# A change to a kernel

A Trainium2 kernel in raw Bass. Each change is traced through the code before it is run; then its result is given, and at the end why.

## The inputs

From the reference program:

~~~python
D_MODEL = 1024
BATCH = 1
SEQ = 512
DEPTH = 2
CHUNK = 64
N_META = 16
BLOCK = 128
HEAD_DIM = 64
ROPE_THETA = 10000.0
RMS_EPS = 1e-6
NEG_INF = -1e30
SWA_HEADS = 8
SWA_KV_HEADS = 2
SWA_GROUP = SWA_HEADS // SWA_KV_HEADS
SWA_WINDOW = 128
SWA_WINDOW_CHUNKS = SWA_WINDOW // CHUNK
FOX_HEADS = 8
N_BRANCHES = 2
Q_A = SWA_HEADS * HEAD_DIM
KV_A = SWA_KV_HEADS * HEAD_DIM
QKV_B = FOX_HEADS * HEAD_DIM
SPLIT_SIZES = (Q_A, KV_A, KV_A, QKV_B, QKV_B, QKV_B, FOX_HEADS, N_BRANCHES * D_MODEL)
N_IN = Q_A + 2 * KV_A + 3 * QKV_B + FOX_HEADS + N_BRANCHES * D_MODEL
N_GROUPS = 4
EXPERTS_PER_GROUP = 8
N_EXPERTS = N_GROUPS * EXPERTS_PER_GROUP
TOP_K = 2
EXPERT_FF = 512
MOE_BLOCK = 128
kernel_name = 'hybrid_swa_sink_fox_hmoe_stream'
_drawn_inputs = setup_inputs
def setup_inputs(seed: int = 0) -> dict:
    key = jax.random.key(seed)
    ks = jax.random.split(key, 20)
    f32 = jnp.float32
    D = D_MODEL
    nrm = lambda k, shape, scale: jax.random.normal(k, shape, f32) * scale
    return {
        'x': nrm(ks[0], (BATCH, SEQ, D), 1.0),
        'meta_tokens': nrm(ks[1], (N_META, D), 1.0),
        'norm1_g': 1.0 + nrm(ks[2], (DEPTH, D), 0.02),
        'w_in': nrm(ks[3], (DEPTH, D, N_IN), D ** -0.5),
        'qk_gain': 1.0 + nrm(ks[4], (DEPTH, 4, HEAD_DIM), 0.02),
        'attn_sinks': nrm(ks[5], (DEPTH, SWA_HEADS), 0.5),
        'b_forget': jnp.linspace(1.0, 6.0, FOX_HEADS, dtype=f32)[None, :] + nrm(ks[6], (DEPTH, FOX_HEADS), 0.1),
        'b_merge': nrm(ks[7], (DEPTH, N_BRANCHES * D), 0.02),
        'w_o_swa': nrm(ks[8], (DEPTH, Q_A, D), Q_A ** -0.5),
        'w_o_fox': nrm(ks[9], (DEPTH, QKV_B, D), QKV_B ** -0.5),
        'w_out': nrm(ks[10], (DEPTH, D, D), D ** -0.5),
        'norm2_g': 1.0 + nrm(ks[11], (DEPTH, D), 0.02),
        'w_router_group': nrm(ks[12], (DEPTH, D, N_GROUPS), D ** -0.5),
        'b_router_group': nrm(ks[13], (DEPTH, N_GROUPS), 0.01),
        'w_router_expert': nrm(ks[14], (DEPTH, D, N_EXPERTS), D ** -0.5),
        'b_router_expert': nrm(ks[15], (DEPTH, N_EXPERTS), 0.01),
        'w_exp_gate': nrm(ks[16], (DEPTH, N_EXPERTS, D, EXPERT_FF), D ** -0.5),
        'w_exp_up': nrm(ks[17], (DEPTH, N_EXPERTS, D, EXPERT_FF), D ** -0.5),
        'w_exp_down': nrm(ks[18], (DEPTH, N_EXPERTS, EXPERT_FF, D), EXPERT_FF ** -0.5),
    }
def setup_inputs(seed=0):
    import zlib
    import numpy as np
    out = dict(_drawn_inputs(seed))
    spreads = {}
    factors = {'qk_gain': 2.881,
     'attn_sinks': 64.0,
     'b_merge': 4.521,
     'b_router_group': 3.441,
     'b_router_expert': 3.485}
    for name, (base, spread) in spreads.items():
        noise = np.random.default_rng([zlib.crc32(name.encode()), seed]).standard_normal(out[name].shape)
        drawn = base * np.exp(spread * noise) if base else spread * noise
        out[name] = __import__('jax').numpy.asarray(drawn.astype(out[name].dtype))
    for name, factor in factors.items():
        out[name] = (out[name] * factor).astype(out[name].dtype)
    return out
~~~

## The kernel

This version passes the check below. Parts that the changes do not touch are left out, as marked.

~~~python
from contextlib import ExitStack
import concourse.bass as bass
import numpy as np
from concourse import mybir
F32 = mybir.dt.float32
BF16 = mybir.dt.bfloat16
I32 = mybir.dt.int32
U32 = mybir.dt.uint32
ALU = mybir.AluOpType
ACT = mybir.ActivationFunctionType
AX = mybir.AxisListType.X
P = 128
D = 1024
SEQ = 512
META = 16
POS = SEQ + META
DEPTH = 2
HD = 64
HEADS = 8
KV = 2
CHUNK = 64
NT = SEQ // P
TILES = NT + 1
KC = D // P
# ... lines 25 to 28 left out
W_KV = HEADS * HD
W_QB = W_KV + 2 * KV * HD
# ... lines 31 to 37 left out
FF = 512
FC = FF // P
PAIRS = EXPERTS // 2
CAP = 64
ROUNDS = -(-POS // CAP)
TAB = ROUNDS * P * PAIRS
NOWHERE = 1 << 20
# ... lines 45 to 50 stand in the diff
    def put(name, a):
        a = np.asarray(a, np.float32)
        full = np.zeros((P, a.shape[1]), np.float32)
        full[:a.shape[0]] = a
        at = sum(c.shape[1] for c in cols)
        CONST[name] = (at, a.shape[1])
        cols.append(full)
# ... lines 58 to 66 left out
    inv = np.power(np.float32(THETA), -np.arange(0, HD, 2, dtype=np.float32) / np.float32(HD)).astype(np.float32)
    cos, sin = np.zeros((P, TILES, HD), np.float32), np.zeros((P, TILES, HD), np.float32)
# ... lines 69 to 79 left out
    return np.concatenate(cols, 1)
NCONST = constants().shape[1]
def attention_plan():
    units = [(j, br, h) for j in [NT] + list(range(NT)) for br in (0, 1) for h in range(HEADS)]
    steps, turns, pvs = [], [], 0
    for v in range(len(units) + 6):
        st = {"score": v if v < len(units) else None, "turn": [], "pv": [], "norm": None, "oturn": None}
        if 0 <= v - 2 < len(units):
            j, br, h = units[v - 2]
            if br == 0:
# ... lines 90 to 99 left out
            for n, s in enumerate(sets):
                st["turn"].append(len(turns))
                turns.append({"unit": v - 2, "blocks": s, "first": n == 0, "last": n == len(sets) - 1, "o": None})
        if 0 <= v - 3 < len(units):
            st["pv"] = [n for n, t in enumerate(turns) if t["unit"] == v - 3]
        if 0 <= v - 4 < len(units) and units[v - 4][2] == HEADS - 1:
            st["norm"] = v - 4
        if 0 <= v - 5 < len(units) and units[v - 5][2] == HEADS - 1:
# ... lines 108 to 113 stand in the diff
            turns[n]["pv_count"] = pvs
    return units, steps, turns
def trunk_kernel(nc, x, meta_tokens, norm1_g, w_in, qk_gain, attn_sinks, b_forget, b_merge, w_o_swa, w_o_fox, w_out,
                 norm2_g, w_router_group, b_router_group, w_router_expert, b_router_expert,
                 w_exp_gate, w_exp_up, w_exp_down, const, out):
    ctx = ExitStack()
    with ctx:
        def sb(name, shape, dt=F32):
            return ctx.enter_context(nc.sbuf_tensor(name, shape, dt))
        def sem(name):
            s = ctx.enter_context(nc.semaphore(name))
            sems.append(s)
            return s
        sems = []
        t_dram = nc.dram_tensor("t_rows", (POS, D), F32, kind="Internal").ap()
# ... lines 129 to 135 left out
        cosv = C("cos").rearrange("p (t d) -> p t d", d=HD)
        sinv = C("sin").rearrange("p (t d) -> p t d", d=HD)
# ... lines 138 to 142 left out
        SLOT = 4096
        wslot = [sb(f"wslot{s}", [P, SLOT]) for s in range(6)]
        h = sb("h", [P, TILES, D])
        xT = sb("xT", [P, KC, POS])
        gainb = sb("gainb", [P, D])
        wr = sb("wr", [P, KC, GROUPS + EXPERTS])
        rbias = sb("rbias", [P, GROUPS + EXPERTS])
        hgain = sb("hgain", [P, 4, HD])
        sinks = sb("sinks", [P, HEADS])
        fbias = sb("fbias", [P, HEADS])
        gbias_rows = sb("gbias_rows", [2 * KC, P])
        gbias = sb("gbias", [P, 2 * KC])
        halfneg = sb("halfneg", [P, HEADS])
        small = sb("small", [P, 160])
        qaT = sb("qaT", [P, 4, POS])
        qbT = sb("qbT", [P, 4, POS])
        arena = sb("arena", [P, 4 * POS + TILES * 512])
        kbT = arena[:, 0:4 * POS].rearrange("p (c n) -> p c n", c=4)
        vb = arena[:, 4 * POS:4 * POS + TILES * 512].rearrange("p (t n) -> p t n", t=TILES)
        vbf = arena[:, 4 * POS:4 * POS + TILES * 512]
        mrgT = arena[:, 0:KC * POS].rearrange("p (c n) -> p c n", c=KC)
        kaT = sb("kaT", [P, KV, POS])
        va = sb("va", [P, TILES, KV * HD])
        work = sb("work", [P, 3104])
# ... lines 167 to 172 left out
        kaf = kaT[:, :, :].rearrange("p c n -> p (c n)")
        xn = [qaf[:, 0:D], qaf[:, D:2 * D], kaf[:, 0:D], work[:, 0:D], work[:, 1700:1700 + D]]
        xsq = qbf[:, 0:D]
        sq, qn1, qn2, rot = (work[:, 512 * k:512 * (k + 1)] for k in range(4))
        qnb = work[:, 2048:3072].rearrange("p (b n) -> p b n", b=2)
        PA = work[:, 0:512].rearrange("p (b n) -> p b n", b=2)
# ... lines 179 to 185 stand in the diff
        sg = arena[:, 2048:2560]
        hh = arena[:, 2560:3072]
        hT = arena[:, 3072:3584].rearrange("p (c n) -> p c n", c=FC)
        ysb = arena[:, 3584:4608]
        ss, rstd = small[:, 0:8], small[:, 8:16]
        hss, hr = small[:, 16:24], small[:, 24:32]
        stat = sb("stat", [P, 3, 80])
        mx, nm, rs = stat[:, 0, :], stat[:, 1, :], stat[:, 2, :]
        esk, den, rden = small[:, 32:40], small[:, 40:48], small[:, 48:56]
# ... lines 195 to 199 left out
        nc3 = sb("nc3", [3 * HEADS, POS], BF16)
        pickb = sb("pickb", [3 * HEADS, HEADS], BF16)
        ps = ctx.enter_context(nc.psum_tensor("ps", [P, 8, 512], F32))
# ... lines 203 to 208 left out
        w_gates = [[sem(f"w_gates{k}_{br}") for br in range(2)] for k in range(4)]
        w_oa, w_ob = sem("w_oa"), sem("w_ob")
        w_o = [sem(f"w_o{k}") for k in range(2)]
# ... lines 212 to 224 left out
        s_prj = sem("s_prj")
# ... lines 226 to 237 left out
        s_S = sem("s_S")
        s_nm = sem("s_nm")
        s_P = sem("s_P")
        s_T = sem("s_T")
        s_Te = [sem(f"s_Te{b}") for b in range(2)]
        s_PV = sem("s_PV")
# ... lines 244 to 250 stand in the diff
        s_res = sem("s_res")
        s_lg = sem("s_lg")
        s_M = sem("s_M")
        s_rank = sem("s_rank")
        s_exl = sem("s_exl")
        s_exd = sem("s_exd")
# ... lines 257 to 281 left out
        def y_tile(i, a):
            if i == NT:
                return arena[0:META, a * D:(a + 1) * D]
            return wslot[4 + i // 2][:, (2 * (i % 2) + a) * D:(2 * (i % 2) + a + 1) * D]
# ... lines 286 to 293 left out
        class Own:
            def __init__(self, eng, s):
                self.eng, self.s, self.n = eng, s, 0
            def link(self, ins):
                self.n += 1
                ins.then_inc(self.s, 1)
                self.eng.wait_ge(self.s, self.n)
# ... lines 301 to 320 left out
        units, steps, turns = attention_plan()
        last_turn = {t["unit"]: n for n, t in enumerate(turns) if t["unit"] is not None}
        oturn_of = {t["o"] // HEADS: n for n, t in enumerate(turns) if t["o"] is not None}
        def block_of(v):
            return v // HEADS
# ... lines 326 to 328 left out
        def keys_of(v):
            j, br, _ = units[v]
            if j == NT:
                return META
            return (COL[j] + P if br else (CHUNK if j else META) + P)
        def score_in(v):
            j, br, _ = units[v]
            at = 512 * (2 + 2 * (v % 2)) + (512 - META if br else 0)
            return psf[0:ROWS[j], at:at + keys_of(v)]
        def prob(v):
            return (PF if units[v][1] else PA)[:, v % 2, :]
        def prob_out(v):
            j, br, _ = units[v]
            n = keys_of(v)
            at = 0 if br else (P - META if j == NT else 2 * P - n)
            return prob(v)[0:ROWS[j], at:at + n]
        def evacuate(eng, copy, n):
            t, b = turns[n], n % 2
            src = ps[:, b, :].rearrange("p (c n) -> p c n", c=4)
            if t["o"] is not None:
                j, br, _ = units[t["o"]]
                return copy((qaT, qbT)[br][:, :, COL[j]:COL[j] + ROWS[j]], src[:, :, 0:ROWS[j]])
            r, nk, nb = ROWS[units[t["unit"]][0]], t["blocks"][0][1], len(t["blocks"])
            before = [m for m in range(n % 2, n, 2) if turns[m]["o"] is None]
            if before:
                eng.wait_ge(s_PV, turns[before[-1]]["pv_count"])
# ... lines 355 to 360 stand in the diff
            n = int(np.prod(shape))
            at = r_n[0]
            r_n[0] += n
            assert r_n[0] <= 2 * D - D + 64
            v = rbuf[:, at:at + n]
            if dt != F32:
                v = v.bitcast(dt)
            names = "abc"[:len(shape)]
            if len(shape) == 1:
                return v
            return v.rearrange("p (" + " ".join(names) + ") -> p " + " ".join(names),
                               **{k: n_ for k, n_ in zip(names[1:], shape[1:])})
# ... lines 373 to 385 left out
        work_M = work[:, 1056:1056 + 2 * TILES * EXPERTS].rearrange("p (a t n) -> p a t n", a=2, t=TILES)
        work_R = work[:, 1376:1376 + 2 * TILES * EXPERTS].rearrange("p (a t n) -> p a t n", a=2, t=TILES)
        def layer(l):
# ... lines 389 to 392 left out
            def load_expert(sp, w, e, s):
                src = w[bass.ds(l, 1), e]
                if w is w_exp_down:
                    sp.dma_start(wslot[s][:, :].rearrange("p (c n) -> p c n", c=FC),
                                 src.rearrange("a b (c p) n -> p (a b c) n", p=P)).then_inc(loaded[s], 16)
                else:
                    sp.dma_start(wslot[s][:, :], src.rearrange("a b (p c) n -> p (a b c n)", p=P)).then_inc(loaded[s], 16)
# ... lines 400 to 404 left out
            def experts_pool(pool):
                token_bound = pool.to_reg(POS - 1)
# ... lines 407 to 416 left out
                def scatter(i, first):
                    if not first:
                        pool.wait_ge(e_scat, 16 * i)
                    pool.tensor_copy(gcol[:, :], tabs[:, slice(0, 1) if first else bass.ds(i, 1), 2:3].bitcast(F32)).then_inc(e_st, 1)
# ... lines 421 to 439 left out
            def experts_tensor(pe):
                def turn_tokens():
                    for c in range(KC):
                        last = pe.transpose(ps[:, 6 + c // 4, (c % 4) * P:(c % 4 + 1) * P], xg[:, c::KC], ident)
                    last.then_inc(e_xgT, 1)
                pe.wait_ge(e_gath, 16)
                turn_tokens()
                with pe.Fori(0, PAIRS) as i:
                    pe.wait_ge(e_xT, 2 * (i + 1))
                    for bank, pair in ((0, (3, 0)), (1, (4, 1))):
# ... lines 450 to 452 left out
                        for c in range(KC):
                            for par, w in ((0, wa), (1, wb)):
                                last = pe.matmul(ps[CAP * par:CAP * (par + 1), bank, :],
                                                 xgT[:, c, CAP * par:CAP * (par + 1)], w[:, c, :],
                                                 start=(c == 0), stop=(c == KC - 1))
                                if c == KC - 1:
                                    last.then_inc(freed[pair[par]], 1)
                    pe.wait_ge(e_h, i + 1)
                    for c in range(FC):
                        last = pe.transpose(ps[:, 4, c * P:(c + 1) * P], hh[:, c * P:(c + 1) * P], ident)
                    last.then_inc(e_hT, 1)
# ... lines 464 to 467 left out
                    for half in range(2):
                        for c in range(FC):
                            for par, s in ((0, 5), (1, 2)):
                                w = wslot[s][:, :].rearrange("p (c n) -> p c n", c=FC)
                                last = pe.matmul(ps[CAP * par:CAP * (par + 1), 2 + half, :],
# ... lines 473 to 475 left out
                                if half == 1 and c == FC - 1:
                                    last.then_inc(freed[s], 1)
                    pe.wait_ge(e_gath, 16 * (i + 2))
                    turn_tokens()
            def experts_scalar(act):
                def tokens_out(i):
                    act.wait_ge(e_xgT, i)
                    for k in range(2):
                        act.copy(xgT[:, 4 * k:4 * k + 4, :].rearrange("p c n -> p (c n)"), ps[:, 6 + k, :]).then_inc(e_xT, 1)
# ... lines 485 to 490 left out
            def experts_vector(dve):
                with dve.Fori(0, PAIRS) as i:
                    dve.wait_ge(e_sg, i + 1)
                    dve.wait_ge(freed[1], i + 1)
                    dve.tensor_tensor(hh, sg, ps[:, 1, :], ALU.mult).then_inc(e_h, 1)
# ... lines 496 to 499 left out
                    for half in range(2):
                        dve.tensor_scalar(ysb[:, half * 512:(half + 1) * 512], ps[:, 2 + half, :], gcol[:, 0:1], None,
                                          ALU.mult).then_inc(e_y, 1)
# ... lines 503 to 505 left out
            with nc.Block() as block:
                @block.sync
                def _(sp):
                    w3 = w_in[bass.ds(l, 1)].rearrange("a (p c) n -> p (a c) n", p=P)
                    wo_a = L(w_o_swa).rearrange("a (c p) n -> p (a c) n", p=P)
                    wo_b = L(w_o_fox).rearrange("a (c p) n -> p (a c) n", p=P)
                    wo = L(w_out).rearrange("a (c p) n -> p (a c) n", p=P)
                    def view(s, c):
                        return wslot[s][:, :].rearrange("p (c n) -> p c n", c=c)
                    def load_y(i):
                        for a in range(2):
                            at = (a * TILES + i) * P
                            sp.dma_start(y_tile(i, a), y_dram[at:at + ROWS[i], :]).then_inc(y_in[i], 16)
# ... lines 519 to 521 left out
                    kvf = wslot[0][:, 0:KC * 264].rearrange("p (c n) -> p c n", c=KC)
                    with sp.If(l > 0):
                        for i in range(1, TILES):
                            load_y(i)
                    sp.dma_start(kvf[:, :, 0:256], w3[:, :, W_KV:W_QB]).then_inc(w_qkv[0], 16)
                    sp.dma_start(kvf[:, :, 256:264], w3[:, :, W_F:W_G]).then_inc(w_f, 16)
                    for c, at in ((1, 0), (2, W_QB), (3, W_KB), (4, W_VB)):
                        if c == 4:
                            sp.wait_ge(s_h, TILES)
                        sp.dma_start(view(c, KC), w3[:, :, at:at + 512]).then_inc(w_qkv[c], 16)
# ... lines 532 to 539 stand in the diff
                        for br in range(2):
# ... lines 541 to 552 stand in the diff
                                sp.dma_start(t_dram[P * k:P * k + ROWS[k], :], xn[k][0:ROWS[k], :]).then_inc(s_tst, 16)
                            continue
                        w, par, _ = next(o for o in ORDER if o[2] == s)
                        sp.wait_ge(*free[s])
                        load_expert(sp, w, slice(par, par + 1), s)
                    experts_sync(sp)
                @block.gpsimd
                def _(pool):
                    own = Own(pool, p_own)
                    with nc.allow_non_contiguous_dma("small parameters"):
                        pool.dma_start(hgain[:, :, :].rearrange("p k n -> p (k n)"),
                                       L(qk_gain).rearrange("a k n -> a (k n)").broadcast_to((P, 4 * HD))).then_inc(s_par, 16)
# ... lines 565 to 573 left out
                    def rsqrt_of_mean(dst, src, n):
                        own.link(pool.tensor_scalar(dst, src, 1.0 / n, EPS, ALU.mult, ALU.add))
                        return pool.tensor_tensor(dst, dst, halfneg[0:dst.shape[0], 0:dst.shape[1]], ALU.pow)
                    def norms(q):
                        for k in range(TILES):
                            r = ROWS[k]
# ... lines 580 to 586 left out
                    for u in range(4 * TILES):
                        c, i = divmod(u, TILES)
                        n = KV if c == 0 else HEADS
                        pool.wait_ge(s_hss, u + 1)
                        rsqrt_of_mean(hr[0:ROWS[i], 0:n], hss[0:ROWS[i], 0:n], HD).then_inc(s_hr, 1)
                    norms(1)
                    pool.wait_ge(s_ent, 1)
                    for a in range(2):
                        for i in range(TILES):
                            r = ROWS[i]
# ... lines 597 to 605 left out
                def _(act):
# ... lines 607 to 615 left out
                    def turned_out(q):
                        for k in range(TILES):
                            r = ROWS[k]
# ... lines 619 to 622 left out
                            for half in range(2):
                                act.wait_ge(s_tp, 2 * (TILES * q + k) + half + 1)
                                src = ps[:, 2 * q + half, :].rearrange("p (c n) -> p c n", c=4)[:, :, 0:r]
                                act.copy(xT[:, 4 * half:4 * half + 4, COL[k]:COL[k] + r], src).then_inc(s_xT, 1)
                    turned_out(0)
                    def head_out(u):
                        c, i = divmod(u, TILES)
                        r = ROWS[i]
# ... lines 631 to 634 left out
                        act.copy(dst[:, 0:n, COL[i]:COL[i] + r], src).then_inc(s_qTe, 1)
                    for u in range(4 * TILES):
                        c, i = divmod(u, TILES)
                        r, n = ROWS[i], (P if c == 0 else 512)
                        act.wait_ge(s_prj, u + 1)
# ... lines 640 to 642 left out
                        if u == TILES:
                            act.wait_ge(s_fz, 1)
                            act.activation(frg[:, 2], frg[:, 1], ACT.Exp, scale=-1.0).then_inc(s_fe, 1)
# ... lines 646 to 649 left out
                    head_out(4 * TILES - 2)
                    head_out(4 * TILES - 1)
                    act.wait_ge(s_gb, 1)
                    act.copy(gbias[:, :], ps[:, 7, 0:2 * KC]).then_inc(s_gbe, 1)
                    def turn_out(n):
                        t = turns[n]
                        b = n % 2
                        act.wait_ge(s_T, n + 1)
                        evacuate(act, act.copy, n).then_inc(s_Te[b], 1)
                    for v, st in enumerate(steps):
                        if st["score"] is not None:
                            j, br, hd = units[v]
                            r = ROWS[j]
                            act.wait_ge(s_nm, v + 1)
                            if hd >= 2:
                                act.wait_ge(s_T, last_turn[v - 2] + 1)
                            elif v >= 16:
                                act.wait_ge(s_T, last_turn[v - 16 + 6] + 1)
                            act.activation(prob_out(v), score_in(v), ACT.Exp, bias=nm[0:r, v:v + 1],
                                           accum_out=rs[0:r, v:v + 1]).then_inc(s_P, 1)
                        if st["norm"] is not None and units[st["norm"]][1] == 0:
                            n = block_of(st["norm"]) // 2
                            j = units[st["norm"]][0]
                            act.wait_ge(s_skin, n + 1)
                            act.activation(esk[0:ROWS[j], :], den[0:ROWS[j], :], ACT.Exp).then_inc(s_esk, 1)
# ... lines 675 to 687 stand in the diff
                    act.activation(r_dg, r_dg, ACT.Exp).then_inc(s_exd, 1)
                    act.wait_ge(s_exl, 2)
                    act.activation(r_d, r_d, ACT.Exp).then_inc(s_exd, 1)
                    experts_scalar(act)
                @block.tensor
                def _(pe):
                    def turn_norm(q, k):
                        r = ROWS[k]
                        pe.wait_ge(s_xn, TILES * q + k + 1)
                        for half in range(2):
                            n = 2 * k + half
                            if n >= 2:
                                pe.wait_ge(s_xT, 2 * TILES * q + n - 1)
                            for c in range(4):
                                last = pe.transpose(ps[:, 2 * q + half, c * P:c * P + r],
                                                    xn[k][0:r, 4 * half + c::KC], ident[0:r, 0:r])
                            last.then_inc(s_tp, 1)
                    for k in range(TILES):
                        turn_norm(0, k)
                    def turn_heads(u):
                        c, i = divmod(u, TILES)
                        r = ROWS[i]
# ... lines 710 to 712 left out
                        for k in range(KV if c == 0 else 4):
                            last = pe.transpose(ps[:, u % 2, k * P:k * P + r], qnb[0:r, u % 2, k * P:(k + 1) * P],
                                                ident[0:r, 0:r])
                        last.then_inc(s_qT, 1)
                    for c in range(CHUNKS):
                        n = 264 if c == 0 else 512
                        s = c
                        w = wslot[s][:, 0:KC * n].rearrange("p (c n) -> p c n", c=KC)
# ... lines 721 to 723 left out
                        for i in range(TILES):
                            u = c * TILES + i
                            r = ROWS[i]
# ... lines 727 to 729 left out
                            for k in range(KC):
                                last = pe.matmul(ps[0:r, 2 + u % 3, 0:n], xT[:, k, COL[i]:COL[i] + r], w[:, k, :],
                                                 start=(k == 0), stop=(k == KC - 1))
                            last.then_inc(s_prj, 1)
# ... lines 734 to 739 left out
                    for j in range(NT):
# ... lines 741 to 743 left out
                        last = pe.matmul(cps[:, j, :], upto, lf[:, j, :], start=False, stop=True)
                    last.then_inc(s_c, 1)
                    pe.wait_ge(s_par, 16 * 8)
                    pe.transpose(ps[:, 7, 0:2 * KC], gbias_rows[:, :], ident[0:2 * KC, 0:2 * KC]).then_inc(s_gb, 1)
# ... lines 748 to 756 left out
                    def score(v):
                        j, br, hd = units[v]
# ... lines 759 to 761 left out
                        part = slice(HD * (hd % 2), HD * (hd % 2) + HD)
                        b = 2 + 2 * (v % 2)
                        if br == 0:
                            q = qaT[part, hd // 2, COL[j]:COL[j] + r]
                            g = hd // (HEADS // KV)
# ... lines 767 to 772 left out
                        q = qbT[part, hd // 2, COL[j]:COL[j] + r]
                        k = kbT[part, hd // 2, :]
                        pk = pickb[:, hd:hd + 1].broadcast_to((3 * HEADS, r))
                        own_ = META if j == NT else P
                        pe.matmul(ps[0:r, b, 512 - META:512], q, k[:, 0:META], start=True, stop=False)
                        last = pe.matmul(ps[0:r, b, 512 - META:512], pk, nc3[:, 0:META], start=False, stop=(j != NT))
# ... lines 779 to 786 left out
                    def turn(n):
                        t = turns[n]
                        b = n % 2
                        if n >= 2:
                            pe.wait_ge(s_Te[b], n // 2)
                        if t["o"] is not None:
                            r = ROWS[units[t["o"]][0]]
                            pe.wait_ge(s_on, block_of(t["o"]) + 1)
                            for c in range(4):
                                last = pe.transpose(ps[:, b, c * P:c * P + r], osb[0:r, c * P:(c + 1) * P], ident[0:r, 0:r])
                            last.then_inc(s_T, 1)
                            return
                        v = t["unit"]
                        r = ROWS[units[v][0]]
                        pe.wait_ge(s_P, v + 1)
                        src = prob(v)
                        for k, (at, n_k, _) in enumerate(t["blocks"]):
                            last = pe.transpose(ps[0:n_k, b, k * P:k * P + r], src[0:r, at:at + n_k], ident[0:r, 0:r])
                        last.then_inc(s_T, 1)
                    def times_v(n):
                        t = turns[n]
                        b = n % 2
# ... lines 809 to 859 stand in the diff
                        pe.wait_ge(s_xT, 2 * (TILES + k + 1))
                        for c in range(KC):
                            last = pe.matmul(ps[0:r, 4, 36 * k:36 * (k + 1)], xT[:, c, COL[k]:COL[k] + r], wr[:, c, :],
                                             start=(c == 0), stop=(c == KC - 1))
                        last.then_inc(s_lg, 1)
                    pe.wait_ge(s_mrg, 2 * KC)
                    for n in range(2):
                        pe.wait_ge(w_o[n], 16)
                    for i in range(TILES):
                        r = ROWS[i]
                        for half in range(2):
                            xu = 2 * i + half
# ... lines 872 to 878 stand in the diff
                            last.then_inc(s_wo, 1)
                        if i:
                            normed_and_routed(i - 1)
                    normed_and_routed(TILES - 1)
                    pe.wait_ge(s_M, 1)
                    for i in range(TILES):
                        r = ROWS[i]
# ... lines 886 to 888 left out
                    for i in range(TILES):
                        r = ROWS[i]
                        last = pe.matmul(ps[:, 5, 160:192], onesb[0:r, :], Mb[0:r, i, :], start=(i == 0), stop=(i == NT))
                    last.then_inc(s_rank, 1)
                    experts_tensor(pe)
                @block.vector
                def _(dve):
                    own = Own(dve, d_own)
                    link = own.link
                    def norm(q, k):
                        r = ROWS[k]
                        dve.wait_ge(s_rstd, TILES * q + k + 1)
                        dve.scalar_tensor_tensor(out=xn[k][0:r, :], in0=h[0:r, k, :], scalar=rstd[0:r, k:k + 1],
                                                 in1=gainb[0:r, :], op0=ALU.mult, op1=ALU.mult).then_inc(s_xn, 1)
                    for k in range(TILES):
                        with dve.If(l > 0):
                            dve.wait_ge(y_in[k], 32)
                            for a in range(2):
                                dve.tensor_tensor(h[0:ROWS[k], k, :], h[0:ROWS[k], k, :], y_tile(k, a),
# ... lines 908 to 912 left out
                        if k:
                            norm(0, k - 1)
                    norm(0, TILES - 1)
                    dve.wait_ge(s_par, 16 * 8)
                    for k in (0, 2):
                        link(dve.tensor_scalar(hgain[:, k, :], hgain[:, k, :], HD ** -0.5, None, ALU.mult))
                    link(dve.memset(frg[:, :, :, :], 0.0))
                    for u in range(CHUNKS * TILES):
                        c, i = divmod(u, TILES)
                        r = ROWS[i]
                        bank = ps[0:r, 2 + u % 3, :]
                        if c == CHUNKS - 1:
                            dve.wait_ge(s_prj, u + 1)
                            dve.tensor_copy(vb[0:r, i, :], bank).then_inc(s_prjfree, 1)
# ... lines 927 to 938 left out
                        dve.tensor_tensor(y1, bank[:, 0:n].rearrange("p (h d) -> p h d", d=HD),
                                          hr[0:r, 0:nh].unsqueeze(2).broadcast_to((r, nh, HD)), ALU.mult).then_inc(s_prjfree, 1)
# ... lines 941 to 946 left out
                        if c >= 2:
                            dve.tensor_tensor(dst.rearrange("p (h d) -> p h d", d=HD), y1, gb, ALU.mult).then_inc(s_qn, 1)
                            continue
                        link(dve.tensor_tensor(y2, y1, gb, ALU.mult))
                        link(dve.tensor_tensor(y1, y2, cosv[0:r, i, :].unsqueeze(1).broadcast_to((r, nh, HD)), ALU.mult))
                        sc = rot[0:r, 0:n].rearrange("p (h d) -> p h d", d=HD)
                        for a, b in ((0, 32), (32, 0)):
                            ins = dve.tensor_tensor(sc[:, :, a:a + 32], y2[:, :, b:b + 32],
                                                    sinv[0:r, i, a:a + 32].unsqueeze(1).broadcast_to((r, nh, 32)), ALU.mult)
                            link(ins)
                        if c == 0:
                            d4 = dst[:, 0:256].rearrange("p (h t d) -> p h t d", t=2, d=HD)
                            dve.tensor_tensor(d4, y1.unsqueeze(2).broadcast_to((r, nh, 2, HD)),
                                              sc.unsqueeze(2).broadcast_to((r, nh, 2, HD)), ALU.add).then_inc(s_qn, 1)
                        else:
                            dve.tensor_tensor(dst.rearrange("p (h d) -> p h d", d=HD), y1, sc, ALU.add).then_inc(s_qn, 1)
                        if u == TILES - 1:
                            z, az = frg[:, 0], frg[:, 1]
                            link(dve.tensor_tensor(z, z, fbias[:, :].unsqueeze(1).broadcast_to((P, TILES, HEADS)), ALU.add))
                            link(dve.tensor_scalar(az, z, -1.0, None, ALU.mult))
# ... lines 967 to 988 left out
                    dve.tensor_scalar(nc3[:, META:POS], ps[0:3 * HEADS, 6, :], -1.0, None, ALU.mult)
                    dve.tensor_scalar(nc3[:, 0:META], ps[0:3 * HEADS, 5, 64:64 + META], -1.0, None, ALU.mult).then_inc(s_ce, 1)
                    dve.wait_ge(s_qT, 4 * TILES)
                    link(dve.memset(PA[:, :, 0:CHUNK], 0.0))
                    for v, st in enumerate(steps):
                        if st["score"] is not None:
                            j, br, hd = units[v]
                            r = ROWS[j]
                            dve.wait_ge(s_S, v + 1)
                            link(dve.tensor_reduce(mx[0:r, v:v + 1], score_in(v), AX, ALU.max))
# ... lines 999 to 1008 stand in the diff
                            r = ROWS[j]
                            v0 = u - HEADS + 1
                            blk = block_of(u)
                            dve.wait_ge(s_nm, u + 1)
                            dve.wait_ge(s_PV, pv_upto(u))
                            if br == 0:
                                dve.tensor_tensor(den[0:r, :], sinks[0:r, :], nm[0:r, v0:v0 + HEADS], ALU.add).then_inc(s_skin, 1)
                                dve.wait_ge(s_esk, blk // 2 + 1)
                                link(dve.tensor_tensor(den[0:r, :], esk[0:r, :], rs[0:r, v0:v0 + HEADS], ALU.add))
                                link(dve.reciprocal(rden[0:r, :], den[0:r, :]))
                            else:
                                link(dve.reciprocal(rden[0:r, :], rs[0:r, v0:v0 + HEADS]))
# ... lines 1021 to 1038 stand in the diff
                        for half in range(2):
                            xu = 2 * i + half
                            hv = h[0:r, i, 512 * half:512 * (half + 1)]
                            dve.wait_ge(s_wo, xu + 1)
                            dve.tensor_tensor(hv, hv, ps[0:r, half, :], ALU.add).then_inc(s_res, 1)
                        if i == 0:
                            dve.wait_ge(s_g2, 16)
                        norm(1, i)
                    def b3(a, n):
                        return a.unsqueeze(2).broadcast_to((P, TILES, n))
                    def first_max(src, top, eq, onehot, n):
# ... lines 1050 to 1052 left out
                        link(dve.tensor_tensor(eq, eq, down, ALU.mult))
# ... lines 1054 to 1065 left out
                    link(dve.tensor_tensor(sel4, r_lg[:, :, GROUPS:].rearrange("p t (g e) -> p t g e", g=GROUPS), og4,
                                           ALU.mult))
                    link(dve.tensor_reduce(r_ein, r_sel.rearrange("p t (g e) -> p t e g", g=GROUPS), AX, ALU.add))
                    first_max(r_ein, r_v1, r_w, r_o[0], PER)
                    link(dve.scalar_tensor_tensor(out=r_e2, in0=r_o[0], scalar=LOWEST, in1=r_ein, op0=ALU.mult, op1=ALU.add))
                    first_max(r_e2, r_v2, r_w, r_o[1], PER)
                    dve.tensor_tensor(r_d, r_v2, r_v1, ALU.subtract).then_inc(s_exl, 1)
                    for a in range(2):
                        link(dve.tensor_tensor(work_M[:, a].rearrange("p t (g e) -> p t g e", g=GROUPS), og4,
                                               r_o[a].unsqueeze(2).broadcast_to((P, TILES, GROUPS, PER)), ALU.mult))
# ... lines 1076 to 1081 left out
                    link(dve.tensor_tensor(r_g[0], r_den, r_pg, ALU.mult))
                    link(dve.tensor_tensor(r_g[1], r_g[0], r_d, ALU.mult))
# ... lines 1084 to 1168 left out
~~~

## The check

Each version is built for the chip and then run in the instruction-level simulator with its race detector on. The run must end, and the outputs must be finite and agree with the reference within bounds. A version can fail by a data race, a semaphore race, a deadlock, NaN or inf, wrong values, a read of memory that it has not written, or a refusal by the build. The simulator fills memory that was never written with NaN and refuses most reads of bytes that still belong to an earlier tile.

## Change 1, to the kernel above

~~~diff
--- before.py
+++ after.py
@@ -45,6 +45,9 @@
 YROWS = 2 * TILES * P
 ROWS = [P] * NT + [META]
 COL = [META + P * i for i in range(NT)] + [0]
+EARLY = 24
+FILL = (2, 2, 2, 1, 1)
+HALF = POS // 2
 CONST = {}
 def constants():
     cols = []
@@ -108,6 +111,15 @@
             st["oturn"] = len(turns)
             turns.append({"unit": None, "blocks": None, "o": v - 5})
         steps.append(st)
+    for st in steps:
+        st["fill"], st["fill_out"] = [[], []], None
+    for g in range(EARLY):
+        place, k = 2 * len(units) * g // EARLY, 0
+        for m in FILL:
+            steps[place // 2]["fill"][place % 2] = [(g, k + a) for a in range(m)]
+            k += m
+            place += 1
+        steps[(place - 1) // 2]["fill_out"] = g
     for st in steps:
         for n in st["pv"]:
             pvs += 1
@@ -179,7 +191,7 @@
         PF = work[:, 512:512 + 2 * POS].rearrange("p (b n) -> p b n", b=2)
         PT = work[:, 1568:2592].rearrange("p (b n) -> p b n", b=2)
         osb = work[:, 2592:3104]
-        sig = work[:, 0:4 * 264].rearrange("p (k n) -> p k n", k=4)
+        sig = work[:, 0:4 * HALF].rearrange("p (k n) -> p k n", k=4)
         rbuf = qbf[:, D:2 * D + 64]
         xg = arena[:, 0:D]
         xgT = arena[:, D:2 * D].rearrange("p (c n) -> p c n", c=KC)
@@ -244,7 +256,10 @@
         s_skin = sem("s_skin")
         s_esk = sem("s_esk")
         s_on = sem("s_on")
-        s_gy = sem("s_gy")
+        s_z = sem("s_z")
+        s_zo = [sem(f"s_zo{k}") for k in range(2)]
+        s_gate = sem("s_gate")
+        s_y = sem("s_y")
         s_sig = sem("s_sig")
         s_mrg = sem("s_mrg")
         s_wo = sem("s_wo")
@@ -355,6 +370,12 @@
             return copy(PT[0:nk, b, :].rearrange("p (c n) -> p c n", c=4)[:, 0:nb, 0:r], src[0:nk, 0:nb, 0:r])
         def sig2(w, br):
             return sig[:, 2 * (w % 2) + br, :]
+        def z_at(g):
+            s, k = divmod(g, wslot[0].shape[1] // HALF)
+            return wslot[s][:, HALF * k:HALF * (k + 1)]
+        def fill_out(eng, copy, g):
+            eng.wait_ge(s_z, g + 1)
+            copy(z_at(g), ps[:, 7, 0:HALF]).then_inc(s_zo[g % 2], 1)
         CHUNKS = 5
         r_n = [0]
         def r(shape, dt=F32):
@@ -532,8 +553,6 @@
                     sp.dma_start(view(5, 4), wo_a).then_inc(w_oa, 16)
                     sp.wait_ge(s_xn, TILES)
                     sp.dma_start(gainb[:, :], L(norm2_g).broadcast_to((P, D))).then_inc(s_g2, 16)
-                    sp.wait_ge(s_prj, TILES)
-                    sp.dma_start(view(0, 4), wo_b).then_inc(w_ob, 16)
                     for n in range(4):
                         s = n + 1
                         sp.wait_ge(s_prj, TILES * (s + 1))
@@ -541,12 +560,15 @@
                             dst = wslot[s][:, :].rearrange("p (c b n) -> p c b n", c=KC, b=2)
                             at = W_G + br * D + n * 256
                             sp.dma_start(dst[:, :, br, :], w3[:, :, at:at + 256]).then_inc(w_gates[n][br], 16)
-                    for n in range(2):
-                        sp.wait_ge(s_gy, 16 * (n + 1) - 2)
-                        sp.dma_start(view(n + 1, 4), wo[:, 4 * n:4 * n + 4, :]).then_inc(w_o[n], 16)
-                    free = {3: (s_gy, 16 * 3 - 2), 4: (s_gy, 16 * 4 - 2), 5: (s_gy, 64), 0: (s_gy, 64),
-                            1: (s_wo, 2 * TILES), 2: (s_wo, 2 * TILES)}
-                    for s in (3, 4, 5, 0, None, 1, 2):
+                    sp.wait_ge(s_z, 16)
+                    sp.dma_start(view(2, 4), wo_b).then_inc(w_ob, 16)
+                    sp.wait_ge(s_z, 24)
+                    sp.dma_start(view(3, 4), wo[:, 0:4, :]).then_inc(w_o[0], 16)
+                    sp.wait_ge(s_sig, 16)
+                    sp.dma_start(view(0, 4), wo[:, 4:8, :]).then_inc(w_o[1], 16)
+                    free = {1: (s_sig, EARLY), 4: (s_gate, 4 * KC - EARLY), 5: (s_y, 2 * KC), 2: (s_y, 2 * KC),
+                            3: (s_wo, 2 * TILES), 0: (s_wo, 2 * TILES)}
+                    for s in (1, 4, 5, 2, None, 3, 0):
                         if s is None:
                             for k in range(TILES):
                                 sp.wait_ge(s_xn, TILES + k + 1)
@@ -675,13 +697,20 @@
                         for n in st["turn"] + ([st["oturn"]] if st["oturn"] is not None else []):
                             if n % 2:
                                 turn_out(n)
+                        if st["fill_out"] is not None and st["fill_out"] % 2 == 0:
+                            fill_out(act, act.copy, st["fill_out"])
                     for w in range(2 * KC):
                         n = w // 2
-                        act.wait_ge(s_gy, 4 * w + 2)
+                        if 2 * w < EARLY:
+                            for k in range(2):
+                                act.wait_ge(s_zo[k], w + 1)
+                        else:
+                            act.wait_ge(s_gate, 2 * (w + 1) - EARLY)
                         if w >= 2:
                             act.wait_ge(s_mrg, w - 1)
                         for br in range(2):
-                            act.activation(sig2(w, br), ps[:, 4 * (w % 2) + br, 0:264], ACT.Sigmoid,
+                            z = z_at(2 * w + br) if 2 * w < EARLY else ps[:, 4 * (w % 2) + br, 0:HALF]
+                            act.activation(sig2(w, br), z, ACT.Sigmoid,
                                            bias=gbias[:, br * KC + n:br * KC + n + 1]).then_inc(s_sig, 1)
                     turned_out(1)
                     act.wait_ge(s_exl, 1)
@@ -809,51 +838,63 @@
                         j, br, hd = units[t["unit"]]
                         r = ROWS[j]
                         pe.wait_ge(s_Te[b], n // 2 + 1)
-                        if hd == 0 and t["first"] and block_of(t["unit"]) >= 2:
-                            pe.wait_ge(s_on, block_of(t["unit"]) - 1)
+                        if hd == 0 and t["first"] and block_of(t["unit"]):
+                            pe.wait_ge(s_on, block_of(t["unit"]))
                         for k, (_, n_k, tile) in enumerate(t["blocks"]):
                             vv = va[0:n_k, tile, HD * (hd // 4):HD * (hd // 4) + HD] if br == 0 else \
                                 vb[0:n_k, tile, HD * hd:HD * (hd + 1)]
-                            last = pe.matmul(ps[0:r, 6 + br, HD * hd:HD * (hd + 1)], PT[0:n_k, b, k * P:k * P + r], vv,
+                            last = pe.matmul(ps[0:r, 6, HD * hd:HD * (hd + 1)], PT[0:n_k, b, k * P:k * P + r], vv,
                                              start=(t["first"] and k == 0),
                                              stop=(t["last"] and k == len(t["blocks"]) - 1))
                         last.then_inc(s_PV, 1)
+                    def gate(g, k, out):
+                        n, half, br = g // 4, g // 2 % 2, g % 2
+                        s = 1 + n // 2
+                        if k == 0 and g % 8 < 2:
+                            pe.wait_ge(w_gates[s - 1][br], 16)
+                        wg = wslot[s][:, :].rearrange("p (c b n) -> p c b n", c=KC, b=2)
+                        return pe.matmul(out, wg[:, k, br, P * (n % 2):P * (n % 2) + P],
+                                         xT[:, k, HALF * half:HALF * (half + 1)], start=(k == 0), stop=(k == KC - 1))
+                    def fill(todo):
+                        for g, k in todo:
+                            if k == 0 and g:
+                                pe.wait_ge(s_zo[(g - 1) % 2], (g - 1) // 2 + 1)
+                            ins = gate(g, k, ps[:, 7, 0:HALF])
+                            if k == KC - 1:
+                                ins.then_inc(s_z, 1)
                     for v, st in enumerate(steps):
                         if st["score"] is not None:
                             score(v).then_inc(s_S, 1)
+                        fill(st["fill"][0])
+                        for n in st["pv"]:
+                            times_v(n)
                         for n in st["turn"]:
                             turn(n)
-                        for n in st["pv"]:
-                            times_v(n)
+                        fill(st["fill"][1])
                         if st["oturn"] is not None:
                             turn(st["oturn"])
                     for b in range(2):
                         pe.wait_ge(s_Te[b], (len(turns) + 1 - b) // 2)
+                        pe.wait_ge(s_zo[b], EARLY // 2)
                     pe.wait_ge(w_oa, 16)
                     pe.wait_ge(w_ob, 16)
                     woA = wslot[5][:, :].rearrange("p (c n) -> p c n", c=4)
-                    woB = wslot[0][:, :].rearrange("p (c n) -> p c n", c=4)
+                    woB = wslot[2][:, :].rearrange("p (c n) -> p c n", c=4)
                     for w in range(2 * KC):
                         n, half = divmod(w, 2)
-                        s = 1 + n // 2
-                        cols = slice(264 * half, 264 * (half + 1))
+                        cols = slice(HALF * half, HALF * (half + 1))
                         bank = 4 * (w % 2)
-                        if n % 2 == 0 and half == 0:
-                            for br in range(2):
-                                pe.wait_ge(w_gates[s - 1][br], 16)
                         if w >= 2:
                             pe.wait_ge(s_mrg, w - 1)
-                        wg = wslot[s][:, :].rearrange("p (c b n) -> p c b n", c=KC, b=2)
-                        for br in range(2):
+                        for br in range(2 if 2 * w >= EARLY else 0):
                             for k in range(KC):
-                                last = pe.matmul(ps[:, bank + br, 0:264], wg[:, k, br, P * (n % 2):P * (n % 2) + P],
-                                                 xT[:, k, cols], start=(k == 0), stop=(k == KC - 1))
-                            last.then_inc(s_gy, 1)
+                                last = gate(2 * w + br, k, ps[:, bank + br, 0:HALF])
+                            last.then_inc(s_gate, 1)
                         for br, (wo_, oT) in enumerate(((woA, qaT), (woB, qbT))):
                             for k in range(4):
-                                last = pe.matmul(ps[:, bank + 2 + br, 0:264], wo_[:, k, n * P:(n + 1) * P],
+                                last = pe.matmul(ps[:, bank + 2 + br, 0:HALF], wo_[:, k, n * P:(n + 1) * P],
                                                  oT[:, k, cols], start=(k == 0), stop=(k == 3))
-                            last.then_inc(s_gy, 1)
+                        last.then_inc(s_y, 1)
                     def normed_and_routed(k):
                         r = ROWS[k]
                         turn_norm(1, k)
@@ -872,7 +913,7 @@
                             if xu >= 2:
                                 pe.wait_ge(s_res, xu - 1)
                             for k in range(KC):
-                                w = wslot[1 + k // 4][:, :].rearrange("p (c n) -> p c n", c=4)
+                                w = wslot[(3, 0)[k // 4]][:, :].rearrange("p (c n) -> p c n", c=4)
                                 last = pe.matmul(ps[0:r, half, :], mrgT[:, k, COL[i]:COL[i] + r],
                                                  w[:, k % 4, 512 * half:512 * (half + 1)], start=(k == 0),
                                                  stop=(k == KC - 1))
@@ -999,10 +1040,6 @@
                             floor = sinks[0:r, hd:hd + 1] if br == 0 else LOWEST
                             dve.tensor_scalar(nm[0:r, v:v + 1], mx[0:r, v:v + 1], floor, -1.0, ALU.max,
                                               ALU.mult).then_inc(s_nm, 1)
-                        for n in st["turn"] + ([st["oturn"]] if st["oturn"] is not None else []):
-                            if n % 2 == 0:
-                                dve.wait_ge(s_T, n + 1)
-                                evacuate(dve, dve.tensor_copy, n).then_inc(s_Te[0], 1)
                         if st["norm"] is not None:
                             u = st["norm"]
                             j, br, _ = units[u]
@@ -1021,18 +1058,24 @@
                             if blk >= 1:
                                 dve.wait_ge(s_T, oturn_of[blk - 1] + 1)
                             dve.tensor_tensor(osb[0:r, :].rearrange("p (h d) -> p h d", d=HD),
-                                              ps[0:r, 6 + br, :].rearrange("p (h d) -> p h d", d=HD),
+                                              ps[0:r, 6, :].rearrange("p (h d) -> p h d", d=HD),
                                               rden[0:r, :].unsqueeze(2).broadcast_to((r, HEADS, HD)),
                                               ALU.mult).then_inc(s_on, 1)
+                        for n in st["turn"] + ([st["oturn"]] if st["oturn"] is not None else []):
+                            if n % 2 == 0:
+                                dve.wait_ge(s_T, n + 1)
+                                evacuate(dve, dve.tensor_copy, n).then_inc(s_Te[0], 1)
+                        if st["fill_out"] is not None and st["fill_out"] % 2:
+                            fill_out(dve, dve.tensor_copy, st["fill_out"])
                     for w in range(2 * KC):
                         n, half = divmod(w, 2)
                         bank = 4 * (w % 2)
-                        dve.wait_ge(s_gy, 4 * w + 4)
+                        dve.wait_ge(s_y, w + 1)
                         dve.wait_ge(s_sig, 2 * w + 2)
                         for br in range(2):
-                            ins = dve.tensor_tensor(sig2(w, br), sig2(w, br), ps[:, bank + 2 + br, 0:264], ALU.mult)
+                            ins = dve.tensor_tensor(sig2(w, br), sig2(w, br), ps[:, bank + 2 + br, 0:HALF], ALU.mult)
                             link(ins)
-                        dve.tensor_tensor(mrgT[:, n, 264 * half:264 * (half + 1)], sig2(w, 0), sig2(w, 1),
+                        dve.tensor_tensor(mrgT[:, n, HALF * half:HALF * (half + 1)], sig2(w, 0), sig2(w, 1),
                                           ALU.add).then_inc(s_mrg, 1)
                     for i in range(TILES):
                         r = ROWS[i]
~~~

### Trace

1. The hunks in order.
   - Constants: `EARLY = 24`, `FILL` (sum 8 = KC), `HALF = 264`.
   - `attention_plan`: `fill` and `fill_out` are added to the steps.
   - `sig` is the same size under a new name.
   - `s_gy` is replaced by `s_z`, `s_zo[2]`, `s_gate`, `s_y`.
   - `z_at` and `fill_out`: bank 7 is copied to wslot 0/1.
   - Sync: `wo_b` goes to slot 2, `wo` to slots 3 and 0, and `free` and the expert order change.
   - Scalar: even fills are copied out, and sigmoids 0..23 read `z_at`.
   - Tensor: PV uses bank 6 only, the `s_on` wait is one block tighter, `gate`/`fill` use bank 7, and `times_v` moves before `turn`. The merge loop has new counts.
   - `w` for w_out comes from slots `(3, 0)`.
   - Vector: even evacuations move after the norm part, odd fills are copied out, the norm reads bank 6, and the merge waits `s_y`.

2. Fill schedule. There are 5 x 2 x 8 = 80 units and 86 steps. `place = 160 * g // 24` gives 0, 6, 13, 20, ..., 153. Each group takes 5 places and the spacing is 6 or 7, so no place is assigned twice. g=0 uses places 0..4 with k 0,1 | 2,3 | 4,5 | 6 | 7, and `fill_out` is at step 2. g=1 ends at place 10, step 5. g=23 uses places 153..157 and ends at step 78, below 86. No step carries two `fill_out` values.

3. Bank 7 handshake. Does group g overwrite an uncopied group g-1? PE waits `s_zo[(g - 1) % 2]` at `(g - 1) // 2 + 1`. For g=1 that is s_zo[0]>=1, for g=2 s_zo[1]>=1, for g=23 s_zo[0]>=12. Each count names the copy of g-1, and each of the two semaphores has one incrementing engine. The group is open across steps, but PV is now in bank 6 and scores use banks 2 to 5, so no other `start` clears bank 7. This closes. For g=0 there is no wait in `fill`: bank 7 last held the gbias transpose that ACT copies with `s_gbe`. Whether PE waits on `s_gbe` lies in lines 748 to 756, which are left out.

4. Slots for z. `4096 // 264 = 15`, so g 0..14 are in slot 0 and 15..23 in slot 1 at up to 2376 columns. Slot 1 holds the gate weights for g 0..7. PE runs g=8..14 before 15 and the copier waits `s_z` 16, so those reads are over. Slot 0 held the chunk 0 weights, and ACT passed `s_prj` for all of them.

5. Reloads.
   - Slot 2 serves g 8..15, and `s_z` 16 covers it.
   - Slot 3 serves g 16..23, and `s_z` 24 covers it.
   - Slot 0 z values 0..14 are read by sigmoids 1..15, and `s_sig` 16 covers them.
   - Slot 1 values end with sigmoid 24, and `s_sig` EARLY covers them.
   - Slot 4 holds g 24..31, eight `s_gate` increments, and 4*8-24 = 8.
   - Slots 5 and 2 wait `s_y` 16, which is the last merge matmul.
   
   These close.

6. Merge loop counts. For w=12 ACT waits `s_gate` 2*13-24 = 2; for w=15, 8. PE increments once per br, so these are met. `s_zo[k] >= w + 1` for w=11 is 12, and each parity has 12 copies. The vector wait `s_y` w+1 follows both branches because the last matmul completes last; the Trainium skill states that matmuls complete in program order. Fine.

7. Tighter PV wait: is it ever missed? `if hd == 0 and t["first"] and block_of(t["unit"])` with `pe.wait_ge(s_on, block_of(...))`. Block 1's first PV waits `s_on` 1, that is, block 0 has been read from bank 6. Since both branches share the bank, the count is right for data. What remains is whether the norm can run at that moment.

8. Step 11 by hand. `score = 11` (block 1, br 1, hd 3). `turn` holds the turns of unit 9. `pv` holds those of unit 8 (block 1, hd 0). `norm = 7` (block 0, br 0, hd 7).
   PE now issues, in order: `score(11)`, `fill`, `times_v` for unit 8, then `turn` for unit 9. The first `times_v` blocks on `pe.wait_ge(s_on, 1)`.

9. Who raises `s_on` to 1? Only the vector norm of u=7, which is in its step 11. It passes `s_S` 12, since score(11) is issued before the blocked wait, and gives `s_nm` 12. The PVs of unit 7 were in PE step 10, so `pv_upto(7)` can be met. Branch 0 then issues `den`, increments `s_skin`, and reaches `dve.wait_ge(s_esk, blk // 2 + 1)`, that is 1.

10. Who raises `s_esk` to 1? ACT, in its step 11, under `st["norm"] is not None and units[...][1] == 0`. That code stands after the score part of the same step. The score part has hd = 3, so `if hd >= 2: act.wait_ge(s_T, last_turn[v - 2] + 1)` waits for the last turn of unit 9. ACT cannot reach the sink `Exp` before this passes.

11. Who raises `s_T` that far? `s_T` is incremented once per turn, only by PE and in turn order, so the count `last_turn[9] + 1` needs unit 9's last turn. `attention_plan` puts unit 9's turns in step 9 + 2 = 11, and PE issues them after `times_v` of unit 8. An earlier turn cannot supply that count.

12. The cycle: PE at PV of unit 8 waits `s_on` from DVE. DVE at norm 7 waits `s_esk` from ACT. ACT at score 11 waits `s_T` from PE's turns of unit 9, which stand behind the PV. Could one link be slack? Earlier, `turn` stood before `times_v`, and block 1 did not wait for `s_on` at all because of the `>= 2` test. Both changes together remove that slack. The cycle does not depend on timing, since each engine takes its stream in order.

13. Does an earlier step block? At step 3, `times_v` is for unit 0, block 0, with no `s_on` wait. In steps 2 to 10 ACT's `s_T` waits need turns in the same PE step, and PE's PV before them waits `s_Te` of turns made a step earlier. ACT evacuates odd turns at the end of its previous step, and DVE evacuates even ones likewise, so these advance. The fills of g=0 and g=1 are copied at steps 2 and 5 by ACT and DVE, behind waits PE has already fed. Step 11 is reached.

14. Remaining place: the sigmoids write `work[:, 0:1056]` over PA and PF. ACT has waited for the last odd turn. The final oturn is the last index, so that odd turn is either the final oturn or the one before it, and every prob read is covered. This closes.

15. Weighing. The g=0 write into bank 7 rests on left-out lines and is only a possibility. The wait cycle of step 11 is certain on every schedule and is fully in printed lines. The forecast is that the run stops with PE, DVE and ACT waiting on each other during attention block 1.

Verdict before the run: it deadlocks (chance of passing: 3 in 100).

### Result

The version deadlocked.

~~~text
DeadlockException: Deadlock detected!
simulate(): machine quiescent with 27 timeline(s) still parked — deadlock:
  core 0 I-1884: parked on SemWait { wait: SyncWait { sync_type: semaphore, id: 167, ant_name: Some("s_on"), wait_mode: sem_ge_imm, wait_value: Some(1), wait_reg: None }, receive_overhead_ns: 29 }
  core 0 I-251: parked on SemWait { wait: SyncWait { sync_type: semaphore, id: 168, ant_name: Some("s_z"), wait_mode: sem_ge_imm, wait_value: Some(16), wait_reg: None }, receive_overhead_ns: 0 }
  core 0 I-4082: parked on SemWait { wait: SyncWait { sync_type: semaphore, id: 166, ant_name: Some("s_esk"), wait_mode: sem_ge_imm, wait_value: Some(1), wait_reg: None }, receive_overhead_ns: 7 }
  core 0 I-472: parked on SemWait { wait: SyncWait { sync_type: semaphore, id: 136, ant_name: Some("s_ss"), wait_mode: sem_ge_imm, wait_value: Some(6), wait_reg: None }, receive_overhead_ns: 35 }
[cut]
~~~

## Trying a fix

Steps 8 to 12 found this: I-1884 waits for `s_on` 1 and I-4082 for `s_esk` 1; the message is cut before any `s_T` line. `s_z` 16 follows from it. The sink `Exp` needs only `s_skin`, so moving it ahead of ACT's score wait keeps PE's new order.

~~~diff
--- before.py
+++ after.py
@@ -680,4 +680,9 @@
                         evacuate(act, act.copy, n).then_inc(s_Te[b], 1)
                     for v, st in enumerate(steps):
+                        if st["norm"] is not None and units[st["norm"]][1] == 0:
+                            n = block_of(st["norm"]) // 2
+                            j = units[st["norm"]][0]
+                            act.wait_ge(s_skin, n + 1)
+                            act.activation(esk[0:ROWS[j], :], den[0:ROWS[j], :], ACT.Exp).then_inc(s_esk, 1)
                         if st["score"] is not None:
                             j, br, hd = units[v]
@@ -690,9 +695,4 @@
                             act.activation(prob_out(v), score_in(v), ACT.Exp, bias=nm[0:r, v:v + 1],
                                            accum_out=rs[0:r, v:v + 1]).then_inc(s_P, 1)
-                        if st["norm"] is not None and units[st["norm"]][1] == 0:
-                            n = block_of(st["norm"]) // 2
-                            j = units[st["norm"]][0]
-                            act.wait_ge(s_skin, n + 1)
-                            act.activation(esk[0:ROWS[j], :], den[0:ROWS[j], :], ACT.Exp).then_inc(s_esk, 1)
                         for n in st["turn"] + ([st["oturn"]] if st["oturn"] is not None else []):
                             if n % 2:
~~~

At step 11 DVE reaches `s_skin` using `score(11)` and PV of unit 7, both issued before PE blocks. ACT can now answer with `s_esk`, DVE raises `s_on`, and PE reaches unit 9's turns. Every branch 0 norm follows this pattern; branch 1 needs no `s_esk`. The new early `s_skin` wait depends on no later ACT work. What remains is a fault hidden behind step 11, chiefly in the slot reloads, or bank 7's first use, which rests on left-out lines. Chance of passing: 86 in 100.

The patched version passed the check.

The run confirms that the wait cycle is gone and that bounds are met; the patched version was not run on a chip. The patch cures the fault and keeps the change whole, `times_v` before `turn` included. At branch 0 norm steps ACT's score `Exp` now also stands behind `s_skin`. Putting `turn` back before `times_v` is another place to mend (not run), but takes back part of the change.

## Why change 1 failed

The deciding rule comes from the code: each queue takes its waits in order, so a wait must not stand ahead of the work that leads to its own increment. In the passing kernel ACT had the same order, but `turn` stood before `times_v` and the `>= 2` test spared block 1. A chip would hang too, since the Trainium skill (Debugging Trainium Hangs) names unsatisfiable semaphore waits as a cause (not run).

The trace in hindsight. The forecast was right, and steps 8 to 12 decided it. The recount agrees with them and with step 2: 80 units, group 23 ending at step 78, and units 8, 9 and 7 as PV, turn and norm of step 11. Step 3 left the first write of g=0 into bank 7 open because of left-out lines. The patched version has the same fill code, so its pass closes that doubt for the simulator only. The counts and slot reloads of steps 3 to 6 and the overlay of step 14 also stand unchanged in the patched version.

To carry over. When a change moves a blocking wait ahead of other work on an in-order queue, or makes it start a block earlier, follow the engines that must raise it through their own order for the first step where it applies, and check that none needs work queued behind it.
